# A change to a kernel

A Trainium2 kernel in raw Bass. Each change is traced through the code before it is run; then its result is given, and at the end why.

## The inputs

From the reference program:

~~~python
D_MODEL = 1024
BATCH = 1
SEQ = 256
DEPTH = 2
N_A_LAYERS = DEPTH // 2
N_B_LAYERS = DEPTH - N_A_LAYERS
POOL_WINDOWS = (2, 4, 8, 16)
N_POOL_GROUPS = len(POOL_WINDOWS)
POOL_GROUP = D_MODEL // N_POOL_GROUPS
HEAD_DIM = 64
N_HEADS = D_MODEL // HEAD_DIM
MOBA_BLOCK = 256
MOBA_TOPK = 3
Q_BLOCK = 128
NUM_BUCKETS = 32
MAX_DISTANCE = 128
D_FF = -(-8 * D_MODEL // (3 * 256)) * 256
EPS = 1e-6
DEPTH_2 = 1
CTX_LEN = 256
GRID_W = 64
HG_HEADS = 4
HG_DK = 128
HG_DV = 128
HG_KEY_WIDTH = HG_HEADS * HG_DK
HG_WIDTH = HG_HEADS * HG_DV
HG_CHUNK = 16
CM_CHUNK = 128
CM_GROUPS = 4
CM_WIDTH = 512
CM_GROUP_DIM = CM_WIDTH // CM_GROUPS
ROWS_PER_CHUNK = CM_CHUNK // GRID_W
SPLIT_IDX = (HG_KEY_WIDTH, 2 * HG_KEY_WIDTH, 3 * HG_KEY_WIDTH, 3 * HG_KEY_WIDTH + HG_WIDTH,
             3 * HG_KEY_WIDTH + 2 * HG_WIDTH, 3 * HG_KEY_WIDTH + 2 * HG_WIDTH + 2 * CM_WIDTH)
D_IN = 3 * HG_KEY_WIDTH + 2 * HG_WIDTH + 2 * CM_WIDTH + 2 * D_MODEL
N_EXPERTS = 64
TOP_K = 8
def setup_inputs(seed=0):
    out = dict(first_inputs(seed))
    for name, value in second_inputs(seed + 1).items():
        if name != "x":
            out[name + "_2"] = value
    return out
def setup_inputs(seed=0):
    import zlib
    import numpy as np
    out = dict(_drawn_inputs(seed))
    spreads = {}
    factors = {'ctx_2': 4.952,
     'c_ctx_2': 5.013,
     'g_post_ffn_2': 4.032,
     'lb_logits_2': 6.733,
     'g_hgrn_out_2': 2.775,
     'cm_ln_b_2': 5.651}
    for name, (base, spread) in spreads.items():
        noise = np.random.default_rng([zlib.crc32(name.encode()), seed]).standard_normal(out[name].shape)
        drawn = base * np.exp(spread * noise) if base else spread * noise
        out[name] = jnp.asarray(drawn.astype(out[name].dtype))
    for name, factor in factors.items():
        out[name] = (out[name] * factor).astype(out[name].dtype)
    return out
~~~

## The kernel

This version passes the check below. Parts that the changes do not touch are left out, as marked.

~~~python
import math
from contextlib import ExitStack, contextmanager
import numpy as np
import concourse.bass as bass
from concourse import mybir
P = 128
T = 256
NT = T // P
D = 1024
KD = D // P
D_FF = 2816
HID = 256
FFN_UNITS = D_FF // HID
EXPERTS = 64
SLOTS = 64
SPILL = 32
ROW = D + EXPERTS
GU_ROW, DOWN_ROW = KD * 2 * HID, 2 * D
EXPERT_ROW = GU_ROW + DOWN_ROW
PLACES = 16
TOP = 8
# ... lines 22 to 28 left out
GLA_HEADS = 4
CHUNK = 16
CM = 512
ADA_GROUPS = ((0, 1, 2, 3), (6, 7, 8, 9), (4, 5, 10, 11))
ADA_LOADS = KD * len(ADA_GROUPS)
EPS = 1e-6
BIG = 1e30
ROUTED_SCALE = 2.5
PIECE = 1024
RAW = 12
# ... lines 39 to 45 left out
def raw_piece(n):
    load = n // 2
    for at in ADA_AT:
        load += at <= load
# ... lines 50 to 69 stand in the diff
                  ("g_pre_mix", 8), ("g_pre_ffn", 8), ("g_hgrn", 1), ("b_ada", 48), ("b_spatial", 4), ("c", 16)):
    FEAT[_name] = (_at, _at + _n)
    _at += _n
NFEAT = _at
# ... lines 74 to 80 left out
CONST = {}
# ... lines 82 to 84 left out
    CONST[_name] = (_at, _at + _n)
    _at += _n
NCONST = _at
# ... lines 88 to 93 left out
def constants():
# ... lines 95 to 106 left out
    levels = [inner]
    for half in (CHUNK, 2 * CHUNK, 4 * CHUNK):
# ... lines 109 to 141 left out
    def add(self, name, k=1):
# ... lines 143 to 154 left out
def program(nc, stream, moe_gu, moe_down, x, ctx, feat, rows, consts, back_c, pool_c, slots_c, select_c, causal_c, buckets_c, rel_bias, w_router,
# ... lines 156 to 158 left out
    AXX = mybir.AxisListType.X
    es = ExitStack()
    with es:
# ... lines 162 to 164 left out
        def place(start, *wanted):
            made = []
            for name, shape, *dt in wanted:
                n = 4 * int(np.prod(shape[1:]))
                assert start + n <= size, (name, start, n)
                made.append(nc.alloc_sbuf_tensor_at(name, shape, dt[0] if dt else f32, offset=slab_at + start))
                start += (n + 31) // 32 * 32
            return (*made, start)
        raw, w_hi, w_lo, x_hi, x_lo, x_tok, xn_at = place(
            0, ("raw", [P, RAW, PIECE]), ("w_hi", [P, RING, PIECE], f32r), ("w_lo", [P, RING, PIECE], f32r),
            ("x_hi", [P, KD, T], f32r), ("x_lo", [P, KD, T], f32r), ("x_tok", [P, NT, D]))
# ... lines 176 to 179 left out
        a_hi, a_lo, a_tok, sg, unit_end = place(
            phase, ("a_hi", [P, NT, HID], f32r), ("a_lo", [P, NT, HID], f32r), ("a_tok", [P, NT, HID]),
            ("sg", [P, NT, HID]))
        pool_m, pool_s, oneh, rb, rv, _ = place(
            unit_end, ("pool_m", [P, 4 * T + 4 * P]), ("pool_s", [P, D]), ("oneh", [BUCKETS, SPAN]),
            ("rb", [BUCKETS, HEADS]), ("rv", [HEADS, SPAN]))
# ... lines 186 to 189 left out
        pt0b, pt1b, _ = place(att_end, ("pt0b", [P, 4, T]), ("pt1b", [P, 4, P]))
        pt0, pt1 = (pt0, pt0b), (pt1, pt1b)
        h2_hi, h2_lo, h2_end = place(att_end, ("h2_hi", [P, KD, T], f32r), ("h2_lo", [P, KD, T], f32r))
        ad, select, ada_out, end = place(h2_end, ("ad", [P, KD, 32]), ("select", [P, 4, P]), ("ada_out", [P, 3, 512]))
        bias, _ = place(size - 4 * HEADS * T, ("bias", [P, HEADS, T]))
        assert end <= size - 4 * HEADS * T
        fin_g, _ = place(unit_end, ("fin_g", [P, D]))
        tail = (size - 4 * (2 * 512 + 2 * D) - 64) // 32 * 32
        s0, gt1, gt2, _ = place(
            tail, ("s0", [P, 2, 512]), ("gt1", [P, D]), ("gt2", [P, D]))
# ... lines 200 to 209 left out
        o_dir, _ = place(o_dir_at, ("o_dir", [P, NT, 512]))
        o_dir_end = o_dir_at + 4 * 2 * NT * 512
        zf_c, _ = place(o_dir_at, ("zf_c", [P, 2, NT, 512]))
        zv_c, _ = place(ki_at, ("zv_c", [P, NT, 512]))
        lbr, gate_rows, ctx_tok, end = place(
            unit_end + 4 * D, ("lbr", [P, 2, 2, 512]), ("gate_rows", [P, 4, D]), ("ctx_tok", [P, NT, D]))
        assert end <= tail
        sgl, u_tok, end = place(phase, ("sgl", [P, NT, 512]), ("u_tok", [P, NT, CM]))
        assert end <= lbend
        vl, ga0, _ = place(xn_at, ("vl", [P, NT, CM]), ("ga0", [P, NT, 512]))
        sq, ga1, gb0, gb1, g_hi, g_lo, end = place(
# ... lines 221 to 223 left out
        squares, _ = place(lbend, ("squares", [P, D]))
        ln_g, ln_b, wst, st8, st8b, mean, end = place(
# ... lines 226 to 228 left out
        wr, br, end = place(phase, ("wr", [P, KD, EXPERTS]), ("br", [P, EXPERTS]))
        assert end <= phase + 4096
        sc, sel, end = place(unit_end + 3072, ("sc", [P, NT, EXPERTS]), ("sel", [P, NT, EXPERTS]))
        wr2_at = end
# ... lines 233 to 236 left out
        two_weights = 2 * 4 * EXPERT_ROW
        own_hi, end = place(tail + 4 * 1024 - two_weights, ("own_hi", [P, 6, 2 * PIECE]))
        own_lo, _ = place(0, ("own_lo", [P, 6, 2 * PIECE]))
        spill_w, end = place(2 * 4 * EXPERT_ROW, ("spill_w", [P, 2, EXPERT_ROW]))
        assert end <= 49152 * 2
# ... lines 242 to 247 stand in the diff
            ("counts", [SLOTS, 8]), ("rest", [SLOTS, 4]), ("wprod", [P, EXPERTS]), ("slt", [P, NSLOT]))
        assert end <= tail + 4 * 1024 - two_weights, (end, tail + 4 * 1024 - two_weights)
# ... lines 250 to 266 stand in the diff
        scratch = nc.dram_tensor("bias_scratch", (HEADS, P, SPAN), f32, kind="Internal").ap()
        y_rows = nc.dram_tensor("y_rows", (T * PLACES, D), f32, kind="Internal").ap()
        h_rows = nc.dram_tensor("h_rows", (T, ROW), f32, kind="Internal").ap()
# ... lines 270 to 272 left out
        def slot_const(name, rows_=P):
            a, b = SLOT[name]
            return slt[0:rows_, a:b]
# ... lines 276 to 278 left out
        ident = const("ident")
# ... lines 280 to 288 left out
        def sem(name):
            assert name not in names
            names.add(name)
            return es.enter_context(nc.semaphore(name))
        loaded = [sem(f"loaded{i}") for i in range(RAW // 2)]
        hi_ready, lo_ready, piece_used = sem("hi_ready"), sem("lo_ready"), sem("piece_used")
# ... lines 295 to 298 left out
        dve_step, act_step, pool_step = sem("dve_step"), sem("act_step"), sem("pool_step")
        in_first, in_second, in_fin, in_gate, in_ctx, in_merge, in_pool, in_router = (
            sem(f"in_{n}") for n in ("first", "second", "fin", "gate", "ctx", "merge", "pool", "router"))
# ... lines 302 to 316 left out
            sem(f"ctx_{n}") for n in ("sums", "decays", "keys_ready", "state_mm", "state_ready"))
# ... lines 318 to 339 left out
        tokens_ready, slots_mm, slots_ready = sem("tokens_ready"), sem("slots_mm"), sem("slots_ready")
        counts_ready, base_mm, spilled_ready, spill_mm, spill_ready = (
# ... lines 342 to 354 stand in the diff
        XR_POOL, XR_FFN0, XR_WO, XR_FFN1, XR_FIN, XR_MIX = 4, 6, 10, 12, 14, 16
        LOADS = stream.shape[0]
        N_PIECES = 2 * (LOADS - ADA_LOADS)
        Z0 = 2 * FFN_UNITS + 6
# ... lines 359 to 365 stand in the diff
            return (0,) if STEPS[s] == (True, SPILL // 2 - 1) else (0, 1)
        def home(p):
# ... lines 368 to 373 stand in the diff
            spill, p = STEPS[s]
# ... lines 375 to 396 left out
        def _(sp):
            def load(l):
                slot, before = l % (RAW // 2), l - RAW // 2
                if before in ADA_AT:
                    sp.wait_ge(ada_used, ADA_AT.index(before) + 1)
                elif before >= 0:
                    sp.wait_ge(lo_ready, 2 * (before + 1 - sum(at < before for at in ADA_AT)))
                sp.dma_start(raw[:, 2 * slot:2 * slot + 2, :].rearrange("p a b -> p (a b)"),
                             stream[l]).then_inc(loaded[slot], 16)
            for t in range(NT):
                sp.dma_start(x_tok[:, t, :], x[t * P:(t + 1) * P, :]).then_inc(in_x[t], 16)
            sp.dma_start(pool_m[:, :], pool_c).then_inc(in_pool, 16)
            sp.dma_start(ft[:, :], feat).then_inc(in_pool, 16)
            load(0)
# ... lines 411 to 418 stand in the diff
                    elif p == 1:
                        sp.wait_ge(lo_ready, N_PIECES - 2 * ((LOADS - 1 - l) % 6))
                    elif p >= 3 and l % 2 == 0:
                        sp.wait_ge((gu_half, gu_done, y_done)[l // 2], MAIN_AT[p - 2 - (p < 5)] + 1)
# ... lines 423 to 457 stand in the diff
            sp.wait_ge(stored, 16 * 3)
        @block.gpsimd
        def _(pool):
            def row(dst, name):
# ... lines 462 to 475 left out
            row(pool_s[:, :], "pool_scale").then_inc(in_second, 16)
# ... lines 477 to 503 left out
            row(ln_b[:, :], "ln_b").then_inc(in_merge, 16)
            pool.dma_start(wst[:, :, :].rearrange("p g q -> p (g q)"), w_spatial).then_inc(in_merge, 16)
            pool.wait_ge(in_gate, 80)
            nc.gpsimd.tensor_tensor(lbr[:, :, 0, :], lbr[:, :, 0, :], lbr[:, :, 1, :], ALU.subtract).then_inc(lb_diff, 1)
            pool.wait_ge(gate_ready, 1)
            for g, dst in enumerate((gt1, gt2)):
                nc.gpsimd.tensor_tensor(dst[:, :], dst[:, :], gate_rows[:, g, :], ALU.add).then_inc(pool_step, 1)
                pool.wait_ge(pool_step, g + 1)
# ... lines 512 to 522 left out
            pool.wait_ge(piece_used, BRANCHED)
            pool.dma_start(wr[:, :, :].rearrange("p k e -> p (k e)"), w_router).then_inc(in_router, 16)
            row(br[:, :], "b_router").then_inc(in_router, 16)
            pool.dma_start(slt[:, :], slots_c).then_inc(in_router, 16)
# ... lines 527 to 537 stand in the diff
                        spill_tile(q)[:, b, wide[0]:wide[1]], None, (moe_gu, moe_down)[part][:, :],
# ... lines 539 to 553 stand in the diff
                pool.indirect_dma_start(
                    y_rows[:, :], bass.IndirectOffsetOnAxis(ap=slot_to[:, TABLE_AT[s]:TABLE_AT[s] + 1], axis=0),
                    y_out[:, s % 2, :], None, bounds_check=T * PLACES - 1, oob_is_err=False
                    ).then_inc(y_stored[s % 2], 16)
# ... lines 558 to 568 stand in the diff
                if 0 < s <= STORED:
                    store_rows(s - 1)
                if s == SPILL_AT[0] - 2:
                    fetch_weights(0, 1)
# ... lines 573 to 578 stand in the diff
            def three(o, l_hi, l_lo, r_hi, r_lo, start, stop, shared=False):
                pe.matmul(o, l_hi, r_hi, start=start, stop=False, skip_group_check=shared)
# ... lines 581 to 595 left out
            def done(last):
                last.then_inc(piece_used, 1)
# ... lines 598 to 684 left out
            def gu(j, waits=False):
                if j == 0:
                    free_fill()
                b = pos.n["fill"] % 2
                slot = piece()
                for jj in range(2):
                    k = 2 * j + jj
                    if waits:
                        wait_h(k)
                    for t in range(NT):
                        c = slice(jj * 512, (jj + 1) * 512)
                        last = three(ps[:, 2 * b + t, :], x_hi[tok(k, t)], x_lo[tok(k, t)], w_hi[:, slot, c],
                                     w_lo[:, slot, c], k == 0, k == KD - 1)
                done(last)
                if j == 3:
                    pos.add("fill")
# ... lines 701 to 967 left out
                    pe.matmul(ps[:, 2, :], const(("after", "before")[d]), zf[:, d, tile, :], start=True, stop=True
                              ).then_inc(rest_sums, 1)
# ... lines 970 to 1055 left out
            for t in range(NT):
                for k in range(KD):
# ... lines 1058 to 1061 left out
                    pe.matmul(ps[:, 4 + t, 0:2 * EXPERTS], x_hi[tok(k, t)],
                              wr2[:, k, :, :].rearrange("p a e -> p (a e)"), start=k == 0, stop=False,
                              skip_group_check=True)
# ... lines 1065 to 1070 left out
            for j in range(3):
                gu(j)
            pe.wait_ge(mask_ready, 1)
# ... lines 1074 to 1084 stand in the diff
            for half in range(2):
                last = pe.matmul(ps[half * SLOTS:(half + 1) * SLOTS, 3, 256:256 + EXPERTS // 2], tokens[:, 0:SLOTS],
# ... lines 1087 to 1089 left out
            def turn_first_rows():
                pe.wait_ge(rows_got[0], 16)
# ... lines 1092 to 1094 left out
                        last = pe.transpose(ps[:, 2 + c, i * P:(i + 1) * P], rows_in[:, 0, k * P:(k + 1) * P], ident)
                    last.then_inc(rows_t, 1)
# ... lines 1097 to 1110 stand in the diff
                            if j == 0 and c == 0 and half == 0:
                                if spill:
                                    pe.wait_ge(spill_in[1], 32 * (p + 1))
                                elif p == 2:
                                    pe.wait_ge(third_in[1], 32)
                                else:
                                    pe.wait_ge(own_in[3 * home(p) + 2], 32 * times(p))
                            rows_ = slice(half * SLOTS, (half + 1) * SLOTS)
                            last = pe.matmul(ps[rows_, y_bank + c, :], aT[:, j, rows_], expert_down(s, half, j, c),
# ... lines 1120 to 1138 stand in the diff
                      start=True, stop=True).then_inc(base_mm, 1)
            spin(20, 2, 0)
            turn_first_rows()
            for s in range(S):
                spill, p = STEPS[s]
                pe.wait_ge(rows_turned, s + 2)
                for k in range(KD):
                    for half in halves(s):
# ... lines 1147 to 1153 stand in the diff
                        last = pe.matmul(ps[rows_, 0, :], x_turned(s)[:, k, rows_], expert_gu(s, half, k), start=k == 0,
                                         stop=k == KD - 1)
# ... lines 1156 to 1170 stand in the diff
                if s:
                    put_down(s - 1)
                pe.wait_ge(a_ready, s + 1)
                for j in range(2):
# ... lines 1175 to 1189 stand in the diff
            def step(ins):
                ins.then_inc(act_step, 1)
                pos.add("step")
                act.wait_ge(act_step, pos("step"))
            def prep(k):
                for _ in range(k):
                    n = pos.n.get("piece", 0)
                    r = raw_piece(n)
                    if n % 2 == 0:
                        at = r // 2 % (RAW // 2)
                        times = r // RAW
# ... lines 1201 to 1203 left out
                        act.wait_ge(loaded[at], full)
                    if pos.i is not None or n >= RING:
                        act.wait_ge(piece_used, pos("piece", 1 - RING))
                    nc.scalar.activation(w_hi[:, n % RING, :], raw[:, r % RAW, :], ACT.Copy).then_inc(hi_ready, 1)
# ... lines 1208 to 1475 left out
            act.wait_ge(piece_used, pos("pe"))
# ... lines 1477 to 1491 left out
            pos.add("fill")
# ... lines 1493 to 1502 stand in the diff
                    if s == STORED:
                        for t in range(NT):
                            act.wait_ge(y_stored[t], 16 * ((STORED + 1 - t) // 2))
                    high, b = y_hi_end if s == S - 1 else y_hi, down_bank(s)
# ... lines 1507 to 1517 stand in the diff
                if s:
# ... lines 1519 to 1524 left out
            for t in range(NT):
                act.wait_ge(added_mm, t + 1)
                root_sums(t, 4, squares_f)
        @block.vector
        def _(dve):
            pos = Pos()
            def step(ins):
                ins.then_inc(dve_step, 1)
                pos.add("step")
                dve.wait_ge(dve_step, pos("step"))
            def prep(k):
                for _ in range(k):
                    n = pos.n.get("piece", 0)
                    dve.wait_ge(hi_ready, pos("piece", 1))
                    nc.vector.tensor_tensor(w_lo[:, n % RING, :], raw[:, raw_piece(n) % RAW, :],
                                            w_hi[:, n % RING, :].bitcast(f32), ALU.subtract).then_inc(lo_ready, 1)
# ... lines 1541 to 2032 left out
            for t in range(NT):
                ins = nc.vector.tensor_scalar(h_tok[:, t, D:ROW], t64[:, t, :], wsum[:, t:t + 1], ROUTED_SCALE,
# ... lines 2035 to 2041 left out
            def first_tokens(rounds):
                for r in rounds:
                    best8 = tokens[:, 8 * r:8 * r + 8]
                    src = keys[:, r % 2, :] if r else ps[0:EXPERTS, 3, 0:T]
                    step(nc.vector.max(best8, src))
                    step(nc.vector.match_replace(keys[:, 1 - r % 2, :], best8, src, 0.0))
# ... lines 2048 to 2066 left out
            nc.vector.match_replace(keys[:, 0, :], tokens[:, 56:64], keys[:, 1, :], 0.0).then_inc(tokens_ready, 1)
            dve.wait_ge(slots_mm, 1)
# ... lines 2069 to 2099 stand in the diff
                    step(nc.vector.tensor_scalar(rest[:, k:k + 1], ps[0:EXPERTS, 1, 261:262], -1.0, float(T - k),
                                                 ALU.mult, ALU.add))
# ... lines 2102 to 2113 stand in the diff
                step(nc.vector.tensor_scalar(weight_at[:, :], tmp32[:, :], slt[:, r:r + 1], float(-P - 1), ALU.add,
                                             ALU.add))
                a, z = SLOT["expert"]
                for half in range(2):
                    rows_ = slice(half * SLOTS, (half + 1) * SLOTS)
                    ins = nc.vector.tensor_scalar(slt[rows_, a + 32:z], owner[rows_, half:SPILL:2], -1.0, float(T + 1),
                                                  ALU.mult, ALU.add)
                    if half == 0:
                        step(ins)
# ... lines 2123 to 2140 stand in the diff
                    at = TABLE_AT[s]
                    n = s - STORED
                    step(nc.vector.tensor_copy(slot_dn[:, n:n + 1], slot_at[:, at:at + 1]))
                    step(nc.vector.tensor_scalar(slot_dn[:, n:n + 1], slot_dn[:, n:n + 1], -1.0, float(T), ALU.mult, ALU.add))
                    nc.vector.tensor_scalar(to_tok[:, s % 2, :], down_from, slot_dn[:, s - STORED:s - STORED + 1], None,
                                            ALU.is_equal).then_inc(to_tok_ready, 1)
                    dve.wait_ge(y_hi_ready, s - STORED + 1)
                    high, low = (y_hi_end, y_lo_end) if s == S - 1 else (y_hi, y_lo)
# ... lines 2149 to 2194 stand in the diff
    import concourse.bacc as _bacc
    from concourse.bass_utils import run_bass_kernel_spmd as _run
    nc, arrays, _ = assemble(_bacc, inputs)
    r = _run(nc, [arrays], core_ids=[0])
    return r.results[0]["out_dram"].reshape(1, T, D)
def stream_of(a):
    pieces = []
    def cols(w, c0, width=512):
        k = w.shape[0] // P
        part = w[:, c0:c0 + width].reshape(k // 2, 2, P, width)
        pieces.extend(part.transpose(0, 2, 1, 3).reshape(k // 2, P, 2 * width))
    def unit_gu(w, c_gate, c_up):
        part = np.stack([w[:, c_gate:c_gate + HID], w[:, c_up:c_up + HID]], 1).reshape(KD // 2, 2, P, 2 * HID)
# ... lines 2208 to 2216 left out
    def ffn(layer):
        gu, down = a["w_gate_up"][layer], a["w_down"][layer]
# ... lines 2219 to 2225 left out
        for _ in range(n):
# ... lines 2227 to 2253 left out
    gu = a["w_expert_gu_2"][0].reshape(EXPERTS, KD, P, 2 * HID).transpose(0, 2, 1, 3).reshape(EXPERTS * P, KD * 2 * HID)
# ... lines 2255 to 2298 left out
~~~

## The check

Each version is built for the chip and then run in the instruction-level simulator with its race detector on. The run must end, and the outputs must be finite and agree with the reference within bounds. A version can fail by a data race, a semaphore race, a deadlock, NaN or inf, wrong values, a read of memory that it has not written, or a refusal by the build. The simulator fills memory that was never written with NaN and refuses most reads of bytes that still belong to an earlier tile. The race detector takes semaphore waits and drains, with what follows from them, as order. Queue order serves between TensorE's matmuls and transposes, except in the row-tile case below; on another engine it does not order a compute instruction's write after an earlier compute instruction's read, whatever the distance. It also counts as data races, when nothing orders them, two engines on one PSUM bank and 32-partition quadrant, reads included; two matmuls from different row tiles of one tiling mode into one bank and quadrant; and two Pool instructions in which different Q7 cores both read or both write the same 16 partitions, the cores being counted from each operand's start partition. A wait on an engine's compute instruction covers its earlier compute instructions. Most reads of SBUF or PSUM bytes last written under another tensor's name are refused, padding included.

## Change 1, to the kernel above

~~~diff
--- before.py
+++ after.py
@@ -50,20 +50,20 @@
     return 2 * load + n % 2
 SPILL_FROM = 6
 ADDED = 3
+LAST = 1
 STEPS = []
 for _p in range(EXPERTS // 2):
     _q = sum(_spill for _spill, _ in STEPS)
-    if (_p - SPILL_FROM) * (SPILL // 2 - ADDED) >= _q * (EXPERTS // 2 - SPILL_FROM):
+    if (_p - SPILL_FROM) * (SPILL // 2 - LAST) >= _q * (EXPERTS // 2 - SPILL_FROM):
         STEPS.append((True, _q))
     STEPS.append((False, _p))
-STEPS += [(True, _q) for _q in range(SPILL // 2 - ADDED, SPILL // 2)]
+STEPS += [(True, _q) for _q in range(SPILL // 2 - LAST, SPILL // 2)]
 STORED = len(STEPS) - ADDED
 MAIN_AT = [STEPS.index((False, _p)) for _p in range(EXPERTS // 2)]
-GROUP_OF = [SPILL // 2 - ADDED - _q if _q <= SPILL // 2 - ADDED else _q for _q in range(SPILL // 2)]
+GROUP_OF = [(_q + SPILL // 4 - 2) % (SPILL // 2 - 1) for _q in range(SPILL // 2 - 1)] + [SPILL // 2 - 1]
 TABLE_AT = [EXPERTS // 2 + GROUP_OF[_p] if _spill else _p for _spill, _p in STEPS]
 SPILL_AT = [STEPS.index((True, _q)) for _q in range(SPILL // 2)]
 FREED_AT = [None] + SPILL_AT[:SPILL // 2 - 1]
-FREED_AT[SPILL // 2 - ADDED + 1:] = [MAIN_AT[EXPERTS // 2 - 2]] + SPILL_AT[SPILL // 2 - ADDED:SPILL // 2 - 2]
 FEAT = {}
 _at = 0
 for _name, _n in (("norm_mixer0", 8), ("norm_mixer1", 8), ("norm_ffn0", 8), ("norm_ffn1", 8), ("kv_norm", 8),
@@ -242,6 +242,8 @@
         h_tok, end = place(routed, ("h_tok", [P, NT, ROW]))
         rows_in, _ = place(routed, ("rows_in", [P, 2, ROW]))
         xT_odd, _ = place(wr2_at, ("xT_odd", [P, KD, P]))
+        rows_third, end_third = place(xn_at + 4 * NT * D + 4 * CONST["levels"][0], ("rows_third", [P, ROW]))
+        assert end_third <= xn_at + 4 * (NT * D + NCONST + GLA_HEADS * P + NFEAT)
         slot_l, slot_at, slot_to, weight_at, owner, w_slot, spilled, e_any, tmp32, counts, rest, wprod, slt, end = place(
             end, ("slot_l", [P, 48]), ("slot_at", [P, 48], i32), ("slot_to", [P, 48], i32), ("weight_at", [P, SPILL], i32), ("owner", [P, SPILL]),
             ("w_slot", [P, 48]), ("spilled", [SLOTS, 3, SPILL]), ("e_any", [SLOTS, SPILL]), ("tmp32", [P, SPILL]),
@@ -250,17 +252,20 @@
         y_out, _ = place(phase, ("y_out", [P, 2, D]))
         gate_s, a_s, aT, end = place(unit_end, ("gate_s", [P, HID]), ("a_s", [P, HID]), ("aT", [P, 2, P]))
         assert end <= unit_end + 6144
-        y_in, end = place(tail + 4 * 1024 - two_weights, ("y_in", [P, TOP + 4, D]))
-        assert end <= tail + 4 * 1024
-        spill_b, _ = place(0, ("spill_b", [P, 2, EXPERT_ROW]))
+        y_in, end = place(0, ("y_in", [P, 12, D]))
+        assert end <= 4 * EXPERT_ROW * 2
+        y_in_rest, _ = place(tail + 4 * 1024 - two_weights, ("y_in_rest", [P, 4, D]))
         y_hi, y_lo, end = place(phase, ("y_hi", [P, D], f32r), ("y_lo", [P, D], f32r))
         assert end <= unit_end
         squares_f, y_hi_end, y_lo_end, _ = place(49152, ("squares_f", [P, D]), ("y_hi_end", [P, D], f32r),
                                                  ("y_lo_end", [P, D], f32r))
         zero_row, _ = place(att_end - 20480, ("zero_row", [P, D]))
-        xT, tokens, keys, end = place(
-            xn_at, ("xT", [P, KD, P]), ("tokens", [EXPERTS, T]), ("keys", [EXPERTS, 2, T]))
+        xT, tokens, group_tokens, keys, end = place(
+            xn_at, ("xT", [P, KD, P]), ("tokens", [EXPERTS, SLOTS]), ("group_tokens", [SPILL, SLOTS]), ("keys", [EXPERTS, 2, T]))
         assert end <= xn_at + 8192
+        left_rank, left_64, _ = place(wr2_at + 4 * KD * 2 * EXPERTS, ("left_rank", [EXPERTS, T]), ("left_64", [EXPERTS, T]))
+        left_128, end = place(unit_end + 3072, ("left_128", [EXPERTS, T]))
+        assert end <= wr2_at
         to_tok, slot_dn, end = place(xn_at + 5120, ("to_tok", [P, 2, T], f32r), ("slot_dn", [P, ADDED]))
         assert end <= xn_at + 8192
         ps = es.enter_context(nc.psum_tensor("ps", [P, 8, 512], f32))
@@ -342,13 +347,12 @@
             sem(n) for n in ("counts_ready", "base_mm", "spilled_ready", "spill_mm", "spill_ready"))
         own_in = [sem(f"own_in{i}") for i in range(6)]
         third_in = [sem(f"third_in{i}") for i in range(2)]
-        rows_got = [sem(f"rows_got{i}") for i in range(2)]
+        rows_got = [sem(f"rows_got{i}") for i in range(3)]
         spill_in = [sem(f"spill_in{i}") for i in range(2)]
         rows_t, rows_turned, w_slot_ready = (sem(n) for n in ("rows_t", "rows_turned", "w_slot_ready"))
         gu_half, gu_done, gate_ready_m, a_ready, a_turned, aT_ready, y_done, y_act, y_dve = (
             sem(n) for n in ("gu_half", "gu_done", "gate_ready_m", "a_ready", "a_turned", "aT_ready", "y_done",
                              "y_act", "y_dve"))
-        shared_ready, shared_stored = sem("shared_ready"), sem("shared_stored")
         y_stored = [sem(f"y_stored{i}") for i in range(2)]
         y_added, y_hi_ready, y_lo_ready, to_tok_ready, added_mm = (
             sem(n) for n in ("y_added", "y_hi_ready", "y_lo_ready", "to_tok_ready", "added_mm"))
@@ -359,7 +363,7 @@
         BRANCHED = N_PIECES - 6 - 8
         S = len(STEPS)
         def spill_tile(q):
-            return spill_b if q > SPILL // 2 - ADDED and (q - SPILL // 2 + ADDED) % 2 else spill_w
+            return spill_w
         def down_bank(s):
             return 0 if s == S - 1 else 2
         def halves(s):
@@ -368,6 +372,14 @@
             return p if p < 2 else (p + 1) % 2
         def times(p):
             return (p + 1) // 2 if p > 2 else 1
+        def stored_in(t, g):
+            return ((own_in[3], 32 * times(EXPERTS // 2 - 2) + 16), (own_in[4], 32 * times(EXPERTS // 2 - 2) + 16),
+                    (third_in[0], 80), (own_in[5], 32 * times(EXPERTS // 2 - 2) + 16))[2 * t + g]
+        def stored_row(t, r):
+            n = TOP * t + r
+            return y_in[:, n, :] if n < 12 else y_in_rest[:, n - 12, :]
+        def rows_of(s):
+            return rows_third[:, :] if s % 3 == 2 else rows_in[:, s % 3, :]
         def x_turned(s):
             return (xT, xT_odd)[s % 2]
         def expert_gu(s, half, k):
@@ -411,8 +423,8 @@
             sp.dma_start(cst[:, :], consts).then_inc(in_first, 16)
             for l in range(1, LOADS):
                 load(l)
-            def own(p):
-                for l in range(6):
+            def own(p, pieces=range(6)):
+                for l in pieces:
                     tile, slot = (own_hi, own_lo)[home(p)], 3 * home(p) + l // 2
                     if p == 0 and l == 0:
                         sp.wait_ge(piece_used, BRANCHED)
@@ -423,35 +435,38 @@
                     e = 2 * p + l % 2
                     part = moe_down if l >= 4 else moe_gu[:, (l // 2) * 2 * PIECE:(l // 2 + 1) * 2 * PIECE]
                     sp.dma_start(tile[:, l, :], part[e * P:(e + 1) * P, :]).then_inc(own_in[slot], 16)
-            def third():
-                sp.wait_ge(piece_used, N_PIECES)
-                sp.wait_ge(rows_got[1], 16)
-                for part, weights in enumerate((moe_gu, moe_down)):
-                    a, b = ((0, GU_ROW), (GU_ROW, EXPERT_ROW))[part]
-                    for half in range(2):
-                        e = 2 * 2 + half
-                        sp.dma_start(spill_w[:, half, a:b], weights[e * P:(e + 1) * P, :]).then_inc(third_in[part], 16)
+            def third(half, a, b):
+                e = 2 * 2 + half
+                weights, first, part = (moe_gu, 0, 0) if b <= GU_ROW else (moe_down, GU_ROW, 1)
+                sp.dma_start(spill_w[:, half, a:b], weights[e * P:(e + 1) * P, a - first:b - first]).then_inc(third_in[part], 16)
             own(0)
+            own(1, (2, 3, 4, 5))
             sp.wait_ge(h_tok_ready, 2)
             sp.dma_start(h_rows[0:T, 0:D].rearrange("(t p) d -> p t d", p=P), h_tok[:, :, 0:D]).then_inc(rows_in_dram, 16)
+            own(1, (0,))
             sp.wait_ge(comb_ready, 1)
             sp.dma_start(h_rows[0:T, D:ROW].rearrange("(t p) d -> p t d", p=P), h_tok[:, :, D:ROW]
                          ).then_inc(rows_in_dram, 16)
-            own(1)
-            third()
-            sp.wait_ge(shared_ready, 2)
-            sp.dma_start(y_rows.rearrange("(t p r) d -> p t r d", p=P, r=PLACES)[:, :, TOP, :], y_out[:, :, :]
-                         ).then_inc(shared_stored, 16)
+            own(1, (1,))
+            sp.wait_ge(piece_used, N_PIECES - 2)
+            third(0, 0, 2 * PIECE)
+            third(1, 2 * PIECE, GU_ROW)
+            third(0, GU_ROW, EXPERT_ROW)
+            third(1, GU_ROW, EXPERT_ROW)
+            sp.wait_ge(piece_used, N_PIECES)
+            sp.wait_ge(rows_got[1], 16)
+            third(0, 2 * PIECE, GU_ROW)
+            third(1, 0, 2 * PIECE)
             for p in range(3, EXPERTS // 2):
                 own(p)
             for b in range(2):
                 sp.wait_ge(y_stored[b], 16 * ((STORED + 1 - b) // 2))
-            for n, (t, g) in enumerate(((0, 0), (0, 1), (0, 2), (1, 0), (1, 1), (1, 2))):
-                if n >= 4:
-                    sp.wait_ge(y_added, n - 3)
-                at = (0, 3, 6, TOP + 1, 1, 4)[n]
-                sp.dma_start(y_in[:, at:at + 3, :], y_rows.rearrange("(t p r) d -> t p r d", p=P, r=PLACES)
-                             [t, :, 3 * g:3 * g + 3, :]).then_inc(own_in[n], 16)
+            for n, (t, g) in enumerate(((0, 0), (0, 1), (1, 0), (1, 1))):
+                if n == 3:
+                    sp.wait_ge(gu_done, MAIN_AT[EXPERTS // 2 - 1] + 1)
+                into = y_in_rest[:, :, :] if n == 3 else y_in[:, 4 * n:4 * n + 4, :]
+                sp.dma_start(into, y_rows.rearrange("(t p r) d -> t p r d", p=P, r=PLACES)[t, :, 4 * g:4 * g + 4, :]
+                             ).then_inc(stored_in(t, g)[0], 16)
             for n, (t, cols) in enumerate(((0, slice(0, D)), (1, slice(0, D // 2)), (1, slice(D // 2, D)))):
                 sp.wait_ge(res_ready, n + 1)
                 sp.dma_start(out[t * P:(t + 1) * P, cols], x_tok[:, t, cols]).then_inc(stored, 16)
@@ -527,11 +542,9 @@
             shifted_lo(KD // 2)
             pool.wait_ge(rows_in_dram, 32)
             def fetch_weights(q, part):
-                if q > SPILL // 2 - ADDED:
+                if q == SPILL // 2 - 1 or q >= SPILL // 2 - LAST:
                     pool.wait_ge(spill_in[part], 32 * q)
-                    pool.wait_ge(y_done if q == SPILL // 2 - ADDED + 1 else (gu_done, y_done)[part], FREED_AT[q] + 1)
-                else:
-                    pool.wait_ge((gu_done, y_done)[part], (FREED_AT[q] if q else MAIN_AT[2]) + 1)
+                pool.wait_ge((gu_done, y_done)[part], (FREED_AT[q] if q else MAIN_AT[2]) + 1)
                 wide = ((0, GU_ROW), (GU_ROW, EXPERT_ROW))[part]
                 for b in range(2):
                     pool.indirect_dma_start(
@@ -539,15 +552,15 @@
                         bass.IndirectOffsetOnAxis(ap=weight_at[:, 2 * GROUP_OF[q] + b:2 * GROUP_OF[q] + b + 1], axis=0),
                         bounds_check=EXPERTS * P - 1, oob_is_err=False).then_inc(spill_in[part], 16)
             def fetch_rows(s):
-                if s >= 2:
-                    pool.wait_ge(rows_turned, s)
-                    pool.wait_ge(w_slot_ready, s - 1)
+                if s >= 3:
+                    pool.wait_ge(rows_turned, s - 1)
+                    pool.wait_ge(w_slot_ready, s - 2)
                 if s == SPILL_AT[0]:
                     pool.wait_ge(spill_ready, 1)
                 pool.indirect_dma_start(
-                    rows_in[:, s % 2, :], None, h_rows[:, :],
+                    rows_of(s), None, h_rows[:, :],
                     bass.IndirectOffsetOnAxis(ap=slot_at[:, TABLE_AT[s]:TABLE_AT[s] + 1], axis=0),
-                    bounds_check=T - 1, oob_is_err=False).then_inc(rows_got[s % 2], 16)
+                    bounds_check=T - 1, oob_is_err=False).then_inc(rows_got[s % 3], 16)
             def store_rows(s):
                 pool.wait_ge(y_act, s + 1)
                 pool.wait_ge(y_dve, s + 1)
@@ -558,11 +571,12 @@
             pool.wait_ge(slots_ready, 1)
             fetch_rows(0)
             fetch_rows(1)
+            fetch_rows(2)
             for s in range(S):
-                if s + 2 < S:
-                    fetch_rows(s + 2)
+                if s + 3 < S:
+                    fetch_rows(s + 3)
                 for q in range(1, SPILL // 2):
-                    if s == FREED_AT[q] + (q == SPILL // 2 - ADDED + 1):
+                    if s == FREED_AT[q]:
                         fetch_weights(q, 0)
                 if s == SPILL_AT[0] - 2:
                     fetch_weights(0, 0)
@@ -573,6 +587,10 @@
                 for q in range(1, SPILL // 2):
                     if s == FREED_AT[q] + 1:
                         fetch_weights(q, 1)
+            pool.wait_ge(stored_in(1, 0)[0], stored_in(1, 0)[1])
+            for r in (1, 2, 3):
+                nc.gpsimd.tensor_tensor(stored_row(1, 0), stored_row(1, 0), stored_row(1, r), ALU.add).then_inc(pool_step, 1)
+                pool.wait_ge(pool_step, 2 + r)
         @block.tensor
         def _(pe):
             pos = Pos()
@@ -1074,11 +1092,11 @@
             for t in range(NT):
                 last = pe.transpose(ps[0:EXPERTS, 3, t * P:(t + 1) * P], key[:, t, :], ident)
             last.then_inc(mask_t, 1)
-            gu(3)
             pe.wait_ge(scores_ready, 1)
             for n in range(4):
                 pe.matmul(ps[:, 4 + n, :], zero[:, :], x_hi[:, 0:2, :].rearrange("p k t -> p (k t)"),
                           start=True, stop=False, skip_group_check=True)
+            gu(3)
             unit_t(b)
             down(0, 0)
             pe.wait_ge(tokens_ready, 1)
@@ -1097,14 +1115,15 @@
             def put_down(s):
                 spill, p = STEPS[s]
                 pe.wait_ge(aT_ready, s + 1)
-                if s == 0:
-                    pe.wait_ge(shared_ready, 2)
-                elif s < STORED:
+                if 0 < s < STORED:
                     pe.wait_ge(y_act, s)
                     pe.wait_ge(y_dve, s)
+                elif s == STORED:
+                    pe.wait_ge(y_act, STORED)
+                    pe.wait_ge(y_dve, STORED)
                 elif STORED < s < S - 1:
                     pe.wait_ge(y_lo_ready, s - STORED)
-                y_bank = 4 if s < STORED else down_bank(s)
+                y_bank = down_bank(s)
                 for j in range(2):
                     for c in range(2):
                         for half in halves(s):
@@ -1120,19 +1139,16 @@
                                              start=j == 0, stop=j == 1)
                 last.then_inc(y_done, 1)
             def add_rows(s):
-                if s == STORED:
-                    pe.wait_ge(y_act, STORED)
-                    pe.wait_ge(y_dve, STORED)
                 pe.wait_ge(to_tok_ready, s - STORED + 1)
                 pe.wait_ge(y_lo_ready, s - STORED + 1)
                 for t in range(NT):
+                    if s == S - 1 and t == 1:
+                        last.then_inc(added_mm, 1)
                     for part, y in enumerate((y_hi_end, y_lo_end) if s == S - 1 else (y_hi, y_lo)):
                         for c in range(2):
                             last = pe.matmul(ps[:, 4 + 2 * t + c, :], to_tok[:, s % 2, t * P:(t + 1) * P],
-                                             y[:, c * 512:(c + 1) * 512], start=s == STORED and part == 0,
-                                             stop=s == S - 1 and part == 1, skip_group_check=True)
-                    if s == S - 1:
-                        last.then_inc(added_mm, 1)
+                                             y[:, c * 512:(c + 1) * 512], start=False,
+                                             stop=s == S - 1 and t == 0 and part == 1, skip_group_check=True)
             pe.wait_ge(slots_ready, 1)
             pe.wait_ge(counts_ready, 1)
             pe.matmul(ps[0:EXPERTS, 1, 256:264], const("before", EXPERTS)[:, 0:EXPERTS], counts[:, :],
@@ -1147,7 +1163,7 @@
                         if spill and k == 0 and half == 0:
                             pe.wait_ge(spill_in[0], 32 * (p + 1))
                         elif not spill and p == 2 and k == 0 and half == 0:
-                            pe.wait_ge(third_in[0], 32)
+                            pe.wait_ge(third_in[0], 64)
                         elif not spill and p != 2 and k % 4 == 0 and half == 0:
                             pe.wait_ge(own_in[3 * home(p) + k // 4], 32 * times(p))
                         rows_ = slice(half * SLOTS, (half + 1) * SLOTS)
@@ -1156,15 +1172,17 @@
                     if k == 3:
                         last.then_inc(gu_half, 1)
                 last.then_inc(gu_done, 1)
+                if s == 0:
+                    pe.wait_ge(spilled_ready, 1)
+                    for k, left in enumerate((keys[:, 0, :], left_64[:, :], left_128[:, :])):
+                        last = pe.matmul(ps[0:SPILL, 1, 256:512], spilled[:, k, :], left, start=k == 0, stop=k == 2)
+                    last.then_inc(spill_mm, 1)
                 if s == 2:
-                    pe.wait_ge(spilled_ready, 1)
                     pe.wait_ge(tokens_ready, 2)
                     for half in range(2):
-                        for k in range(3):
-                            pe.matmul(ps[half * SLOTS:(half + 1) * SLOTS, 6, 0:SPILL // 2],
-                                      tokens[:, (k + 1) * SLOTS:(k + 2) * SLOTS], spilled[:, k, half:SPILL:2],
-                                      start=k == 0, stop=k == 2)
-                    pe.matmul(ps[:, 6, 32:32 + SPILL], slot_const("row", EXPERTS), e_any[:, :], start=True,
+                        pe.matmul(ps[half * SLOTS:(half + 1) * SLOTS, 1, 256:256 + SPILL // 2], group_tokens[:, :],
+                                  ident[0:SPILL, half:SPILL:2], start=True, stop=True)
+                    pe.matmul(ps[:, 1, 288:288 + SPILL], slot_const("row", EXPERTS), e_any[:, :], start=True,
                               stop=True).then_inc(spill_mm, 1)
                 if s >= STORED + 2:
                     add_rows(s - 2)
@@ -1175,15 +1193,16 @@
                     last = pe.transpose(ps[:, 1, j * P:(j + 1) * P], a_s[:, j * P:(j + 1) * P], ident)
                 last.then_inc(a_turned, 1)
             def add_stored_rows(t):
-                pe.wait_ge(y_added, t + 3)
+                pe.wait_ge(y_added, t + 1)
                 for c in range(2):
-                    pe.matmul(ps[:, 4 + 2 * t + c, :], ident, y_in[:, (TOP + 1) * t, c * 512:(c + 1) * 512], start=False,
-                              stop=False, skip_group_check=True)
-            add_stored_rows(0)
+                    last = pe.matmul(ps[:, 4 + 2 * t + c, :], ident, stored_row(t, 0)[:, c * 512:(c + 1) * 512],
+                                     start=False, stop=t == 1, skip_group_check=True)
+                return last
             put_down(S - 1)
             add_rows(S - 2)
-            add_stored_rows(1)
+            add_stored_rows(0)
             add_rows(S - 1)
+            add_stored_rows(1).then_inc(added_mm, 1)
         @block.scalar
         def _(act):
             pos = Pos()
@@ -1493,10 +1512,6 @@
             pos.add("pe", 2)
             act.wait_ge(rows_t, 1)
             nc.scalar.activation(xT[:, 0:4, :].rearrange("p k c -> p (k c)"), ps[:, 2, :], ACT.Copy).then_inc(rows_turned, 1)
-            act.wait_ge(piece_used, pos("pe"))
-            for t in range(NT):
-                nc.scalar.activation(y_out[:, t, :], ps[:, 4 + 2 * t:6 + 2 * t, :].rearrange("p a b -> p (a b)"), ACT.Copy
-                                     ).then_inc(shared_ready, 1)
             def take_down(s):
                 act.wait_ge(y_done, s + 1)
                 if s >= STORED:
@@ -1507,11 +1522,9 @@
                     nc.scalar.activation(high[:, :], ps[:, b:b + 2, :].rearrange("p a b -> p (a b)"), ACT.Copy
                                          ).then_inc(y_hi_ready, 1)
                     return
-                if s < 2:
-                    act.wait_ge(shared_stored, 16)
-                else:
+                if s >= 2:
                     act.wait_ge(y_stored[s % 2], 16 * (s // 2))
-                nc.scalar.activation(y_out[:, s % 2, 0:512], ps[:, 4, :], ACT.Copy).then_inc(y_act, 1)
+                nc.scalar.activation(y_out[:, s % 2, 0:512], ps[:, 2, :], ACT.Copy).then_inc(y_act, 1)
             for s in range(S):
                 act.wait_ge(gu_done, s + 1)
                 nc.scalar.activation(gate_s[:, :], ps[:, 0, 0:HID], ACT.Silu).then_inc(gate_ready_m, 1)
@@ -2069,31 +2082,35 @@
             step(nc.vector.tensor_copy(slot_l[:, 0:32], ps[:, 3, 256:288]))
             slot_tables(0, 32).then_inc(slots_ready, 1)
             def turn_rows(s):
-                dve.wait_ge(rows_got[s % 2], 16 * (s // 2 + 1))
+                dve.wait_ge(rows_got[s % 3], 16 * (s // 3 + 1))
                 if s >= 2:
                     dve.wait_ge(gu_done, s - 1)
                 for a in range(4):
                     for g in range(4):
                         ins = nc.vector.transpose(
                             x_turned(s)[32 * a:32 * (a + 1), :, 32 * g:32 * (g + 1)],
-                            rows_in[32 * g:32 * (g + 1), s % 2, 0:D].rearrange("p (k a i) -> p k a i", k=KD, a=4)[:, :, a, :])
+                            rows_of(s)[32 * g:32 * (g + 1), 0:D].rearrange("p (k a i) -> p k a i", k=KD, a=4)[:, :, a, :])
                 ins.then_inc(rows_turned, 1)
             def slot_weight(s):
                 if s:
                     dve.wait_ge(w_slot_ready, s)
                 a, _ = SLOT["expert"]
                 step(nc.vector.scalar_tensor_tensor(wprod[:, :], down_from[:, 0:EXPERTS], slt[:, a + TABLE_AT[s]:a + TABLE_AT[s] + 1],
-                                                    rows_in[:, s % 2, D:ROW], ALU.is_equal, ALU.mult))
+                                                    rows_of(s)[:, D:ROW], ALU.is_equal, ALU.mult))
                 nc.vector.reduce_sum(w_slot[:, s:s + 1], wprod[:, :], AXX).then_inc(w_slot_ready, 1)
             def count_spilled():
                 step(nc.vector.tensor_scalar(keys[:, 1, :], keys[:, 0, :], 0.5, None, ALU.is_ge))
-                step(nc.vector.reduce_sum(counts[:, 0:1], keys[:, 1, :], AXX))
+                step(nc.vector.tensor_tensor_scan(left_rank[:, :], keys[:, 1, :], keys[:, 1, :], 0.0, ALU.add, ALU.max))
+                step(nc.vector.tensor_copy(counts[:, 0:1], left_rank[:, T - 1:T]))
                 for k in range(3):
                     step(nc.vector.tensor_scalar(counts[:, k + 1:k + 2], counts[:, 0:1], float(k * SLOTS) + 0.5,
                                                  None, ALU.is_ge))
                 step(nc.vector.tensor_tensor(counts[:, 4:5], counts[:, 1:2], counts[:, 2:3], ALU.add))
                 step(nc.vector.tensor_tensor(counts[:, 5:6], counts[:, 4:5], counts[:, 3:4], ALU.add))
                 nc.vector.memset(counts[:, 6:8], 0.0).then_inc(counts_ready, 1)
+                for k, left in ((1, left_64), (2, left_128)):
+                    step(nc.vector.scalar_tensor_tensor(left[:, :], left_rank[:, :], float(k * SLOTS) + 0.5, keys[:, 0, :],
+                                                        ALU.is_ge, ALU.mult))
             def place_spilled():
                 dve.wait_ge(base_mm, 1)
                 for k in range(3):
@@ -2102,12 +2119,24 @@
                     step(nc.vector.tensor_scalar(spilled[:, k, :], slot_const("down", EXPERTS)[:, 0:SPILL], rest[:, k:k + 1],
                                                  counts[:, k + 1:k + 2], ALU.is_equal, ALU.mult))
                 step(nc.vector.tensor_tensor(e_any[:, :], spilled[:, 0, :], spilled[:, 1, :], ALU.add))
-                nc.vector.tensor_tensor(e_any[:, :], e_any[:, :], spilled[:, 2, :], ALU.add).then_inc(spilled_ready, 1)
+                step(nc.vector.tensor_tensor(e_any[:, :], e_any[:, :], spilled[:, 2, :], ALU.add))
+                step(nc.vector.tensor_tensor(spilled[:, 2, :], spilled[:, 2, :], spilled[:, 1, :], ALU.subtract))
+                nc.vector.tensor_tensor(spilled[:, 1, :], spilled[:, 1, :], spilled[:, 0, :], ALU.subtract
+                                        ).then_inc(spilled_ready, 1)
+            def first_of_groups(rounds):
+                for r in rounds:
+                    best8 = group_tokens[:, 8 * r:8 * r + 8]
+                    src = keys[0:SPILL, r % 2, :] if r else ps[0:SPILL, 1, 256:512]
+                    if r == SLOTS // 8 - 1:
+                        nc.vector.max(best8, src).then_inc(tokens_ready, 1)
+                        return
+                    step(nc.vector.max(best8, src))
+                    step(nc.vector.match_replace(keys[0:SPILL, 1 - r % 2, :], best8, src, 0.0))
             def spill_tables():
-                dve.wait_ge(spill_mm, 1)
-                step(nc.vector.tensor_copy(slot_l[:, 32:48], ps[:, 6, 0:SPILL // 2]))
+                dve.wait_ge(spill_mm, 2)
+                step(nc.vector.tensor_copy(slot_l[:, 32:48], ps[:, 1, 256:256 + SPILL // 2]))
                 step(slot_tables(32, 48))
-                step(nc.vector.tensor_copy(owner[:, :], ps[:, 6, 32:32 + SPILL]))
+                step(nc.vector.tensor_copy(owner[:, :], ps[:, 1, 288:288 + SPILL]))
                 step(nc.vector.tensor_scalar(tmp32[:, :], owner[:, :], 0.0, float(1 << 20), ALU.is_equal, ALU.mult))
                 step(nc.vector.scalar_tensor_tensor(tmp32[:, :], owner[:, :], float(P), tmp32[:, :], ALU.mult, ALU.add))
                 r, _ = SLOT["row"]
@@ -2123,18 +2152,11 @@
                     else:
                         ins.then_inc(spill_ready, 1)
                 dve.wait_ge(spill_ready, 1)
-            def add_stored(t, first, last):
-                for r in range(first, last + 1):
-                    if r % 3 == 0 or r == 1:
-                        dve.wait_ge(own_in[3 * t + r // 3], 32 * times(EXPERTS // 2 - (1, 2)[t]) + 16)
-                    row = r if t == 0 else (TOP + 1 + r if r < 3 else r - 2)
-                    sums = y_in[:, (TOP + 1) * t, :]
-                    ins = nc.vector.tensor_tensor(sums, sums, y_in[:, row, :], ALU.add)
-                    if r == TOP or t == 0 and r in (3, 6):
-                        ins.then_inc(y_added, 1)
-                        dve.wait_ge(y_added, 4 if t else (r + 2) // 3)
-                    else:
-                        step(ins)
+            def add_stored(t, into, ranks):
+                for r in ranks:
+                    for g in (into // 4, r // 4):
+                        dve.wait_ge(*stored_in(t, g))
+                    step(nc.vector.tensor_tensor(stored_row(t, into), stored_row(t, into), stored_row(t, r), ALU.add))
             def take_down(s):
                 dve.wait_ge(y_done, s + 1)
                 if s >= STORED:
@@ -2149,46 +2171,44 @@
                     nc.vector.tensor_tensor(low[:, :], wide(0, down_bank(s)), high[:, :].bitcast(f32), ALU.subtract
                                             ).then_inc(y_lo_ready, 1)
                     return
-                if s < 2:
-                    dve.wait_ge(shared_stored, 16)
-                else:
+                if s >= 2:
                     dve.wait_ge(y_stored[s % 2], 16 * (s // 2))
-                nc.vector.tensor_copy(y_out[:, s % 2, 512:1024], ps[:, 5, :]).then_inc(y_dve, 1)
+                nc.vector.tensor_copy(y_out[:, s % 2, 512:1024], ps[:, 3, :]).then_inc(y_dve, 1)
             count_spilled()
             place_spilled()
-            first_tokens(range(8, 12))
             dve.wait_ge(rows_t, 2)
             nc.vector.tensor_copy(xT[:, 4:8, :].rearrange("p k c -> p (k c)"), ps[:, 3, :]).then_inc(rows_turned, 1)
             slot_weight(0)
             dve.wait_ge(rows_turned, 2)
             turn_rows(1)
             slot_weight(1)
-            first_tokens(range(12, 20))
             for s in range(S):
                 dve.wait_ge(gate_ready_m, s + 1)
                 dve.wait_ge(w_slot_ready, s + 1)
                 nc.vector.scalar_tensor_tensor(a_s[:, :], gate_s[:, :], w_slot[:, s:s + 1], ps[:, 0, HID:2 * HID],
                                                ALU.mult, ALU.mult).then_inc(a_ready, 1)
+                if s == 0:
+                    dve.wait_ge(spill_mm, 1)
+                    first_of_groups(range(4))
+                if s == 1:
+                    first_of_groups(range(4, 8))
+                if s == S - 1:
+                    add_stored(0, 0, range(5, 7))
+                    nc.vector.tensor_tensor(stored_row(0, 0), stored_row(0, 0), stored_row(0, 7), ALU.add).then_inc(y_added, 1)
+                if s:
+                    take_down(s - 1)
                 if s + 2 < S:
                     turn_rows(s + 2)
                     slot_weight(s + 2)
-                if s == 1:
-                    first_tokens(range(28, 31))
-                    nc.vector.max(tokens[:, 248:256], keys[:, 1, :]).then_inc(tokens_ready, 1)
                 if s == 2:
                     spill_tables()
+                if s == S - 2:
+                    add_stored(0, 0, range(1, 5))
                 if s == S - 1:
-                    add_stored(1, 7, 8)
-                if s:
-                    take_down(s - 1)
-                if s == 0:
-                    first_tokens(range(20, 28))
-                if s == S - 3:
-                    add_stored(0, 1, 7)
-                if s == S - 2:
-                    add_stored(0, 8, 8)
-                    add_stored(1, 1, 6)
+                    add_stored(1, 4, (5, 6, 7))
             take_down(S - 1)
+            dve.wait_ge(pool_step, 5)
+            nc.vector.tensor_tensor(stored_row(1, 0), stored_row(1, 0), stored_row(1, 4), ALU.add).then_inc(y_added, 1)
             for t in range(NT):
                 gated_residual(t, 4, gt2, res_ready, 1 + t)
 def kernel(**inputs):
~~~

### Trace

1. The hunks, in order.
- Schedule: `LAST = 1`; new `STEPS`, `GROUP_OF`, `FREED_AT`.
- New tile `rows_third`, placed over `cst` from `CONST["levels"][0]`.
- `y_in` moves to offset 0, `y_in_rest` sits on `own_hi`, `spill_b` is removed; new `group_tokens`, `left_rank`, `left_64`, `left_128`.
- A third `rows_got`; `shared_ready` and `shared_stored` are removed.
- Helpers `stored_in`, `stored_row`, `rows_of`.
- SP: `own(1)` split, `third` in six DMAs, four final loads.
- Pool: weight waits, three row buffers, three final adds.
- PE: the zeroing of banks 4 to 7 moves before `gu(3)`; down results go to banks 2 and 3; `add_rows` always `start=False`; spill matmuls into bank 1.
- ACT: the shared copy is removed; `take_down` reads bank 2.
- DVE: scan, `first_of_groups`, tables from bank 1, `take_down` before `turn_rows`, new adds.

2. Schedule. The test is (p−6)·15 ≥ q·26. Spill 0 enters at p=6, so `SPILL_AT[0]` = 6. Spill 14 needs (p−6)·15 ≥ 364, met at p=31. S = 48, `STORED` = 45; step 43 is main 30, 44 spill 14's predecessor position needs a count: the tail is main 30, spill 14, main 31, spill 15, so these are steps 44, 45, 46, 47. `GROUP_OF` is (q+6)%15 plus 15, a permutation of 0..15.

3. Semaphore totals. `times(30)` = 15, `home(30)` = 1. The home-1 experts are 1, 4, 6, …, 30: fifteen loads of 32, so 480 + 16 = 496 on `own_in[3..5]`, as `stored_in` has it. `third_in[0]` takes four DMAs, 64, matching PE's wait; `third_in[1]` takes two, 32. The final load lifts `third_in[0]` to 80, after `y_stored` waits that follow step 2. `own_in[3]` for p=1 still receives pieces 0 and 1, and PE waits for the full 32. `pool_step` is 2 from the gate adds and reaches 5. `added_mm` and `y_added` each get two increments. The counts agree.

4. Final loads into `y_in` over `own_lo`. `y_stored[0]` ≥ 16·23 covers `store_rows(44)`, which follows `y_act` 45 and so `y_done` of main 30, the last reader of `own_lo`. `y_in_rest` is 4·4096 bytes, pieces 0 and 1 of `own_hi`, read by the gu of step 46; `sp.wait_ge(gu_done, MAIN_AT[31] + 1)` closes that.

5. Banks 2 and 3. `put_down(0)` lost its wait; does it overrun the readers of `turn_first_rows`? ACT's copy of bank 2 and DVE's copy of bank 3 both increment `rows_turned`, and gu of step 0 waits for 2. Later steps wait `y_act` and `y_dve` at s. At s=45 both copies of step 44 are awaited; at s=46, `y_lo_ready` 1, which follows `y_hi_ready`. ACT's `y_hi` write waits `y_stored`. Step 47 writes banks 0 and 1 after `aT_ready` 48, which follows the last readers of both.

6. Bank 1, columns 256:512. The s=0 matmul writes partitions 0:32 after `spilled_ready`, so after DVE's read of `ps[0:EXPERTS, 1, 261:262]`. DVE's round 0 reads `ps[0:SPILL, 1, 256:512]` twice, in `max` and `match_replace`. PE's next write to bank 1 is `pe.transpose(ps[:, 1, j * P:(j + 1) * P], …)`, gated by `pe.wait_ge(a_ready, s + 1)`. Does `a_ready` 1 cover DVE's reads?

7. DVE order at s=0: `scalar_tensor_tensor(a_s …).then_inc(a_ready, 1)`, then `dve.wait_ge(spill_mm, 1)`, then `first_of_groups(range(4))`. The increment comes before the reads, so it does not cover them. PE order at s=0: gu, `gu_done`, the spill matmuls with `spill_mm`, no `add_rows`, no `put_down`, `pe.wait_ge(a_ready, 1)`, the two transposes into bank 1, columns 0:256, all 128 partitions. No printed line between them waits on a DVE event later than `a_ready`. After `spill_mm` 1 and `a_ready` 1, PE writes bank 1 quadrant 0 while DVE reads bank 1 quadrant 0 at other columns. The Trainium skill, PSUM — Partial Sum Buffer, states that two engines on one bank and quadrant collide even at disjoint columns. The check counts that as a data race.

8. The same bank at s=2. PE writes `ps[:, 1, 256:272]` and `ps[:, 1, 288:320]` after `tokens_ready` 2, raised in DVE's iteration 1 after `a_ready` 2. The reader of `a_turned` copies bank 1 into `aT` for step 1; its line is left out. `put_down(1)`, which waits `aT_ready` 2, comes after these matmuls on PE, so no printed PE wait orders them after that copy. Then `spill_tables` reads bank 1 after DVE's `a_ready` 3 and `spill_mm` 2, while PE's step-2 transposes need only `a_ready` 3. This is a second unordered pair in bank 1; in the passing code these results lay in bank 6.

9. Earlier places, briefly. The zeroing matmuls still follow `scores_ready`; `gu(3)` targets `2 * b + t`, banks 0 to 3, so its flags do not clear banks 4 to 7, where the shared result now stays. `tokens` shrinks to 64 columns and `first_tokens` beyond round 7 is removed; the space in `xn_at` is 4096+256+256+2048 = 6656 bytes, under 8192. `left_128` overlays `sc` and `sel`, 1024 bytes, ending at `wr2_at`. `left_rank` and `left_64` lie in the upper half of `xT_odd`'s 4096 bytes only if `4 * KD * 2 * EXPERTS` were below 4096; it equals 4096, so they begin just past it. What else lives there is left out. `rows_third` overwrites `cst` from "levels" on; the order of the constants and the place of `down_from` are left out. The scan has both SBUF inputs at partition 0, and `memset` to `counts[:, 6:8]` is followed by stepped writes to other tiles.

10. Row buffers. `fetch_rows(3)` overwrites `rows_in[:, 0]` after `rows_turned` 2 and `w_slot_ready` 1, which cover step 0's readers. For s=47 it waits `rows_turned` 46 and `w_slot_ready` 45, step 44's readers. `spill_ready` at `fetch_rows(6)` comes in Pool's iteration 3, after DVE's iteration 2; no cycle forms, since `fetch_rows(4)`, the last fetch that DVE's iteration 2 needs, is issued in iteration 1.

11. Weighing. The counts close, and no cycle or illegal operand appears in the printed lines. The bank-1 pair of step 7 is unordered on every schedule and is met in the first expert step; step 8 repeats it. The asserts on unseen constants could refuse the build first, but nothing printed suggests so. The expected first failure is a PSUM bank conflict between PE's transposes and DVE's reads in bank 1.

Verdict before the run: it fails with a data race (chance of passing: 10 in 100).

### Result

The version failed with a data race.

~~~text
PsumBankConflict: PSUM bank conflict (core 0): DVE READ(ps) and the earlier PE WRITE(ps) both use PSUM bank 1, partitions 0-31, and nothing orders them: the earlier instruction is PE instruction #4031 and engine DVE is only synchronized with PE instructions through #4029.
Prior Instruction I-5582 :  PE Matmult out=[dt.float32@ps_set+640:[[4096, 128], [1, 128]]] in=[dt.float32@cst_56_set:[[1152, 128], [1, 128]], dt.float32@a_s_176_set+128:[[256, 128], [1, 128]]] start_tensor_calc=True stop_tensor_calc=True is_transpose=True tile_size=(128, 128) tile_position=(0, 0)  update:S[a_turned]++1
Current Instruction I-9943 : DVE Max wait:S[spill_mm]>=1 out=[dt.float32@group_tokens_188_set:[[64, 32], [1, 8]]] in=[dt.float32@ps_set+768:[[4096, 32], [1, 256]]]  update:S[dve_step]++1
~~~

## Trying a fix

Steps 7 and 8 found this. I-5582, PE #4031, is the step-0 transpose of `a_s` into bank 1; I-9943 is `first_of_groups` round 0's `max`, ordered only through PE #4029. Bank 1 must be read before `a_ready`, and step 2 must wait for `aT_ready` 2.

~~~diff
--- before.py
+++ after.py
@@ -1180,4 +1180,5 @@
                 if s == 2:
                     pe.wait_ge(tokens_ready, 2)
+                    pe.wait_ge(aT_ready, 2)
                     for half in range(2):
                         pe.matmul(ps[half * SLOTS:(half + 1) * SLOTS, 1, 256:256 + SPILL // 2], group_tokens[:, :],
@@ -2134,8 +2135,5 @@
                     step(nc.vector.match_replace(keys[0:SPILL, 1 - r % 2, :], best8, src, 0.0))
             def spill_tables():
-                dve.wait_ge(spill_mm, 2)
-                step(nc.vector.tensor_copy(slot_l[:, 32:48], ps[:, 1, 256:256 + SPILL // 2]))
                 step(slot_tables(32, 48))
-                step(nc.vector.tensor_copy(owner[:, :], ps[:, 1, 288:288 + SPILL]))
                 step(nc.vector.tensor_scalar(tmp32[:, :], owner[:, :], 0.0, float(1 << 20), ALU.is_equal, ALU.mult))
                 step(nc.vector.scalar_tensor_tensor(tmp32[:, :], owner[:, :], float(P), tmp32[:, :], ALU.mult, ALU.add))
@@ -2184,4 +2182,11 @@
             slot_weight(1)
             for s in range(S):
+                if s == 0:
+                    dve.wait_ge(spill_mm, 1)
+                    first_of_groups(range(1))
+                if s == 2:
+                    dve.wait_ge(spill_mm, 2)
+                    step(nc.vector.tensor_copy(slot_l[:, 32:48], ps[:, 1, 256:256 + SPILL // 2]))
+                    step(nc.vector.tensor_copy(owner[:, :], ps[:, 1, 288:288 + SPILL]))
                 dve.wait_ge(gate_ready_m, s + 1)
                 dve.wait_ge(w_slot_ready, s + 1)
@@ -2189,6 +2194,5 @@
                                                ALU.mult, ALU.mult).then_inc(a_ready, 1)
                 if s == 0:
-                    dve.wait_ge(spill_mm, 1)
-                    first_of_groups(range(4))
+                    first_of_groups(range(1, 4))
                 if s == 1:
                     first_of_groups(range(4, 8))
~~~

Every DVE read of the spill results in bank 1 now precedes `a_ready` 1 or 3, which the next transposes await, and the step-2 matmuls follow the copy into `aT`. PE raises `spill_mm` before it waits for `a_ready`, so no cycle forms in the printed lines. The instructions keep their count. The risk is a second fault further on, in the tiles laid over others such as `rows_third`, or in the final additions, which the first fault may have hidden. Chance of passing: 72 in 100.

The patched version passed the check.

The pass confirms that DVE's bank-1 reads, once before `a_ready`, end the conflict (not run on a chip). It cures the fault with real ordering, but step 0's `a_s` write now waits for round 0. "must be read before" is too strong: a PE wait before the transposes would also serve. "The instructions keep their count" overlooks the added PE wait on `aT_ready`, which rests on a left-out copy and was not tested alone.

## Why change 1 failed

The rule comes from the Trainium skill, PSUM — Partial Sum Buffer: two engines on one bank and quadrant collide, even at disjoint columns. In the passing kernel the spill results lay in bank 6, and DVE's read of `ps[0:EXPERTS, 1, 261:262]` came before `a_ready`. On a chip, the skill gives status 1004 and wrong read data when such accesses overlap.

The trace in hindsight. Step 7 decided it. Step 2 holds one false phrase, "step 43 is main 30": step 43 is main 29 and main 30 is step 44, as the same step then lists. Step 8 rested partly on the left-out `aT` copy; its pairs were not reached in the failing run, and the patched version orders them. Step 9 rested on left-out constants and neighbours of `left_rank`. The build succeeded, so the asserts doubted in step 11 hold, and the patched version keeps those placements.

To carry over. When a change puts a new matmul result into spare columns of a PSUM bank already in use, list every access to that bank and quadrant, by any engine, reads included. Check that waits, with what follows from them, order every two accesses by different engines, in one direction or the other. A semaphore that is incremented before a read does not put a later write after that read.
